# Hybrid gated convolution and multi-head retention block with a normalized output

A Trainium2 kernel in Tile, and a series of changes to it. Each change is traced through the code, then its result is given.

The kernel streams weight blocks of 128 by 2048 through one list `seq`; for each block after the first two, which `pre_norm` loads and splits, `load` brings the raw data in on the sync queue and `cut` splits it into a high and a low F32R part on the scalar and vector engines, and the tensor engine multiplies every block into PSUM banks. Each block streamed by `proj_chunk` yields an evacuation closure that reads its bank, while entries of `marks` place the attention steps of every head between blocks and `bg` feeds in the convolution taps a few at a time. The first six evacuations are held until `token_row` has produced the per-token scale `row` and the `ret` pool has opened in place of `xin`. Tiles of one tag share the slots of their pool in the order in which the code first writes them, and tracked accesses put every wait between the engines. After the heads, the merge gates, the layer norm, the output projection and the final norm finish the 256 rows.

## The inputs

The reference program's inputs, by name, type and shape:

~~~text
x: float32 [1, 256, 2048]
meta_tokens: float32 [16, 2048]
norm_g: float32 [1, 2048]
w_in: float32 [1, 2048, 22528]
conv_w: float32 [1, 31, 2048]
conv_b: float32 [1, 2048]
conv_ln_w: float32 [1, 2048]
conv_ln_b: float32 [1, 2048]
conv_out: float32 [1, 2048, 2048]
ret_gn_w: float32 [1, 4096]
ret_gn_b: float32 [1, 4096]
ret_out: float32 [1, 4096, 2048]
w_out: float32 [1, 2048, 2048]
final_norm_g: float32 [2048]
~~~

## The kernel

This version passes the check below.

~~~python
from contextlib import ExitStack
import numpy as np
import concourse.bass as bass
import concourse.tile as tile
from concourse import mybir
from concourse._compat import with_exitstack
from concourse.masks import make_identity
F32 = mybir.dt.float32
F32R = mybir.dt.float32r
AF = mybir.ActivationFunctionType
ALU = mybir.AluOpType
PSUM = bass.MemoryType.PSUM
P = 128
D = 2048
KT = D // P
NMETA = 16
SEQ = 256
L = NMETA + SEQ
TAPS = 31
PAD = TAPS - 1 - NMETA
HEADS = 8
DV = 512
NB = 16
EPS = 1e-6
A0, B0, G0, Q0, K0, V0, R0, MA0, MB0 = 0, 16, 32, 48, 64, 80, 112, 144, 160
C_CB, C_LW, C_LB, C_GW, C_GB, C_CW = 0, 16, 32, 48, 80, 112
NPAR = C_CW + NB * TAPS
@with_exitstack
def hybrid_kernel(ctx: ExitStack, tc, xt, xrow, xnat, par, fg, cs, dec, win, cout, rout, wout, out):
    nc = tc.nc
    stage = ctx.enter_context(tc.tile_pool(name="stage", bufs=2))
    pers = ctx.enter_context(tc.tile_pool(name="pers", bufs=1))
    tmp = ctx.enter_context(tc.tile_pool(name="tmp", bufs=2))
    accp = ctx.enter_context(tc.tile_pool(name="accp", bufs=4, space=PSUM))
    misc = ctx.enter_context(tc.tile_pool(name="misc", bufs=4, space=PSUM))
    def bank(pool=misc):
        return pool.tile([P, 512], F32, tag="ps", name="ps")
    def split(src, hi, lo):
        nc.scalar.activation(out=hi, in_=src, func=AF.Copy)
        nc.vector.tensor_tensor(out=lo, in0=src, in1=hi.bitcast(F32), op=ALU.subtract)
    seq = []
    def stream(src, use):
        seq.append((src, use))
    LOADS, SPLITS = 3, 3
    raws, parts = {}, {}
    def load(i, pieces=1):
        if i < len(seq):
            raws[i] = stage.tile([P, D], F32, tag="raw", name="raw", bufs=LOADS)
            for c in range(pieces):
                w = slice(c * D // pieces, (c + 1) * D // pieces)
                nc.sync.dma_start(out=raws[i][:, w], in_=seq[i][0][:, w])
    def cut(i, pieces=1):
        if i < len(seq):
            hi = stage.tile([P, D], F32R, tag="whi", name="whi", bufs=SPLITS)
            lo = stage.tile([P, D], F32R, tag="wlo", name="wlo", bufs=SPLITS)
            raw = raws.pop(i)
            for c in range(pieces):
                w = slice(c * D // pieces, (c + 1) * D // pieces)
                split(raw[:, w], hi[:, w], lo[:, w])
            parts[i] = (hi, lo)
    par_sb = pers.tile([P, NPAR], F32, name="par_sb")
    cs_sb = pers.tile([P, 2, L], F32, name="cs_sb")
    idle = pers.tile([P, KT], F32, name="idle")
    nc.gpsimd.memset(idle, 0.0)
    ident = pers.tile([P, P], F32, name="ident")
    make_identity(nc, ident)
    ones = pers.tile([P, P], F32, name="ones")
    nc.gpsimd.memset(ones, 1.0 / D)
    nhalf = pers.tile([P, 4], F32, name="nhalf")
    warm = pers.tile([P, 1], F32, name="warm")
    nc.vector.memset(warm, 0.0)
    nc.scalar.activation(out=warm, in_=warm, func=AF.Sigmoid)
    nc.gpsimd.memset(nhalf, -0.5)
    u_sb = [pers.tile([P, PAD + L], F32, name=f"u{i}") for i in range(2)]
    for u in u_sb:
        nc.gpsimd.memset(u[:, 0:PAD], 0.0)
    def pcol(base, i):
        return par_sb[:, base + i:base + i + 1]
    def rsqrt_cols(dst, src, n, scale):
        t = tmp.tile([P, n], F32, tag="rs", name="rs")
        nc.vector.tensor_scalar(out=t, in0=src, scalar1=scale, scalar2=EPS, op0=ALU.mult, op1=ALU.add)
        nc.gpsimd.tensor_tensor(out=dst, in0=t, in1=nhalf[:, 0:n], op=ALU.pow)
    hn = pers.tile([P, KT, 2, L], F32R, name="hn")
    hn_hi, hn_lo = hn[:, :, 0], hn[:, :, 1]
    c_sb = pers.tile([P, NB, SEQ], F32, tag="cm", name="c_sb")
    yb = pers.tile([P, NB, SEQ], F32, name="yb")
    row = pers.tile([P, L], F32, name="row")
    rcol = pers.tile([P, 3], F32, name="rcol")
    CH = 4
    LAST = L - 32
    xin_cm = tc.tile_pool(name="xin", bufs=1)
    xin = xin_cm.__enter__()
    x_sb = xin.tile([P, KT, L + 1], F32, name="x_sb")
    xr = xin.tile([P, 3, D], F32, name="xr")
    cols = xin.tile([P, 3], F32, name="cols")
    lhs = xin.tile([P, 3, P], F32, name="lhs")
    pst = pers.tile([96, P], F32R, name="pst")
    nc.gpsimd.memset(pst.bitcast(F32), 0.0)
    def warm_up(n):
        ps = bank()
        for _ in range(n):
            nc.tensor.matmul(ps[:, 0:P], lhsT=ident, rhs=ident, start=True, stop=True)
    def pre_norm():
        raw, hi, lo = [], [], []
        for i in range(2):
            raw.append(stage.tile([P, D], F32, tag="raw", name="raw", bufs=LOADS))
            hi.append(stage.tile([P, D], F32R, tag="whi", name="whi", bufs=SPLITS))
            lo.append(stage.tile([P, D], F32R, tag="wlo", name="wlo", bufs=SPLITS))
            parts[i] = (hi[i], lo[i])
        n = KT // CH
        for c in range(CH):
            s = slice(c * n, (c + 1) * n)
            w = slice(c * 512, (c + 1) * 512)
            if c == 0:
                nc.sync.dma_start(out=x_sb[:, 0:2], in_=xt[:, 0:2])
                nc.sync.dma_start(out=raw[0][:, w], in_=seq[0][0][:, w])
                nc.sync.dma_start(out=x_sb[:, 2:n], in_=xt[:, 2:n])
            else:
                nc.sync.dma_start(out=x_sb[:, s], in_=xt[:, s])
                nc.sync.dma_start(out=raw[0][:, w], in_=seq[0][0][:, w])
            nc.sync.dma_start(out=raw[1][:, w], in_=seq[1][0][:, w])
        for i in range(2, LOADS):
            load(i)
        for c in range(CH):
            w = slice(c * 512, (c + 1) * 512)
            for k in range(c * n, (c + 1) * n):
                g = x_sb[:, k, L:L + 1]
                nc.scalar.activation(out=hn_hi[:, k], in_=x_sb[:, k, 0:L], func=AF.Copy, scale=g)
                nc.vector.scalar_tensor_tensor(out=hn_lo[:, k], in0=x_sb[:, k, 0:L], scalar=g,
                                               in1=hn_hi[:, k].bitcast(F32), op0=ALU.mult, op1=ALU.subtract)
            for i in range(2):
                split(raw[i][:, w], hi[i][:, w], lo[i][:, w])
    def first_pair():
        accs = [bank(accp) for _ in range(2)]
        ws = [parts.pop(i) for i in range(2)]
        n = KT // CH
        for c in range(CH):
            for acc, (hi, lo) in zip(accs, ws):
                project(acc, hi, lo, range(c * n, (c + 1) * n))
        return accs
    def load_rows():
        for t in range(3):
            n = P if t < 2 else 32
            nc.sync.dma_start(out=xr[0:n, t], in_=xrow[0:n, t])
    def token_sums():
        nc.gpsimd.memset(cols, 1.0)
        for t in range(3):
            n = P if t < 2 else 32
            nc.scalar.activation(out=xr[0:n, t], in_=xr[0:n, t], func=AF.Square, accum_out=cols[0:n, t:t + 1])
        rsqrt_cols(rcol, cols, 3, 1.0 / D)
        for t in range(3):
            nc.vector.tensor_copy(out=lhs[:, t], in_=rcol[:, t:t + 1].broadcast_to([P, P]))
        for c in range(1, 3):
            nc.gpsimd.dma_start(out=rcol[32 * c:32 * c + 32, 2:3], in_=rcol[0:32, 2:3])
    def last32(pool, a, n):
        t = pool.tile([P, n, 3, 32], F32, tag="rt1", name="last")
        for c in range(3):
            nc.scalar.copy(out=t[:, :, c], in_=a[:, :, LAST:L])
        return t.rearrange("p n c t -> p n (c t)")
    def token_row():
        rps = bank()
        for t in range(2):
            nc.tensor.matmul(rps[:, t * P:(t + 1) * P], lhsT=lhs[:, t], rhs=ident, start=True, stop=True)
        nc.tensor.matmul(rps[:, 2 * P:L], lhsT=lhs[0:32, 2], rhs=ident[0:32, 16:32], start=True, stop=True)
        nc.vector.tensor_copy(out=row, in_=rps[:, 0:L])
    def scale_tables():
        nc.vector.tensor_tensor(out=cs_sb, in0=cs_sb, in1=row.unsqueeze(1).broadcast_to([P, 2, L]), op=ALU.mult)
    def project(acc, hi, lo, ks=range(KT)):
        for k in ks:
            w = hi[:, k * P:(k + 1) * P]
            nc.tensor.matmul(acc[:, 0:L], lhsT=w, rhs=hn_hi[:, k], start=(k == 0), stop=False)
            nc.tensor.matmul(acc[:, 0:L], lhsT=w, rhs=hn_lo[:, k], start=False, stop=False)
        for k in ks:
            nc.tensor.matmul(acc[:, 0:L], lhsT=lo[:, k * P:(k + 1) * P], rhs=hn_hi[:, k],
                             start=False, stop=(k == KT - 1))
    def project_wide(acc, hi, lo, a):
        both = acc.rearrange("p (h t) -> p h t", h=2)
        for k in range(KT):
            if k == KT - 1:
                for j in range(KT):
                    nc.tensor.matmul(acc[:, 0:SEQ], lhsT=lo[:, j * P:(j + 1) * P], rhs=a[:, j, 0],
                                     start=False, stop=False)
            nc.tensor.matmul(both, lhsT=hi[:, k * P:(k + 1) * P], rhs=a[:, k], start=(k == 0), stop=(k == KT - 1))
    def halves(acc, out):
        t = tmp.tile([P, SEQ], F32, tag="half", name="half")
        nc.scalar.copy(out=t, in_=acc[:, SEQ:])
        nc.vector.tensor_tensor(out=out, in0=acc[:, 0:SEQ], in1=t, op=ALU.add)
    def contract(acc, hi, lo, a_hi, a_lo, kts, col):
        n = len(kts)
        for j, k in enumerate(kts):
            nc.tensor.matmul(acc, lhsT=hi[:, k, col], rhs=a_hi[:, k], start=(j == 0), stop=False)
            nc.tensor.matmul(acc, lhsT=hi[:, k, col], rhs=a_lo[:, k], start=False, stop=False)
        for j, k in enumerate(kts):
            nc.tensor.matmul(acc, lhsT=lo[:, k, col], rhs=a_hi[:, k], start=False, stop=(j == n - 1))
    HELD = 6
    seen = [2]
    def proj_chunk(blk, n, evac):
        def use(hi, lo, acc=None):
            if acc is not None:
                return lambda: evac(acc)
            acc = bank(misc if 4 <= seen[0] <= HELD else accp)
            seen[0] += 1
            if n == L:
                project(acc, hi, lo)
            else:
                project_wide(acc, hi, lo, hn[:, :, :, NMETA:])
            return lambda: evac(acc)
        stream(win[blk], use)
    bg = []
    ret = None
    st = {}
    def conv_ops(h):
        ops = []
        for t in range(TAPS):
            def op(t=t):
                for j in range(2):
                    blk = 2 * h + j
                    u, c = u_sb[j], c_sb[:, blk]
                    w = pcol(C_CW, blk * TAPS + t)
                    if t == 0:
                        nc.scalar.activation(out=c, in_=u[:, 0:SEQ], func=AF.Identity, scale=w, bias=pcol(C_CB, blk))
                    else:
                        nc.vector.scalar_tensor_tensor(out=c, in0=u[:, t:t + SEQ], scalar=w, in1=c,
                                                       op0=ALU.mult, op1=ALU.add)
            ops.append(op)
        return ops
    def head(h):
        s = {}
        st[h] = s
        def sig_b(j):
            def f(acc):
                t = ret.tile([P, L], F32, tag="sgb", name="sgb", bufs=2)
                s["b", j] = t
                nc.vector.tensor_tensor(out=t, in0=acc[:, 0:L], in1=row, op=ALU.mult)
                nc.scalar.activation(out=t, in_=t, func=AF.Sigmoid)
                nc.vector.tensor_tensor(out=t, in0=t, in1=row, op=ALU.mult)
            return f
        def glu(j):
            def f(acc):
                nc.vector.tensor_tensor(out=u_sb[j][:, PAD:], in0=acc[:, 0:L], in1=s["b", j], op=ALU.mult)
                if j == 1:
                    bg.extend(conv_ops(h))
            return f
        def rot(which, j, n):
            def f(acc):
                t = ret.tile([P, 2, n], F32, tag=f"rt{j}", name=f"rt{j}")
                s[which, j] = t
                if n == SEQ:
                    x = tmp.tile([P, SEQ], F32, tag="sg", name="sg")
                    halves(acc, x)
                    acc = x
                nc.vector.tensor_tensor(out=t, in0=acc[:, 0:n].unsqueeze(1).broadcast_to([P, 2, n]),
                                        in1=cs_sb[:, :, L - n:], op=ALU.mult)
                if j == 1:
                    t0, t1 = s[which, 0], t
                    r = ret.tile([P, 2, n], F32, tag=which + "r", name=which + "r")
                    nc.vector.tensor_tensor(out=r[:, 0], in0=t0[:, 0], in1=t1[:, 1], op=ALU.subtract)
                    nc.vector.tensor_tensor(out=r[:, 1], in0=t1[:, 0], in1=t0[:, 1], op=ALU.add)
                    hi = ret.tile([P, 2, n], F32R, tag=which + "hi", name=which + "hi")
                    lo = ret.tile([P, 2, n], F32R, tag=which + "lo", name=which + "lo")
                    split(r, hi, lo)
                    s[which] = (r, hi, lo)
            return f
        def val(j):
            def f(acc):
                if j == 0:
                    s["v"] = ret.tile([P, 4, L], F32, tag="vT", name="vT")
                nc.scalar.copy(out=s["v"][:, j], in_=acc[:, 0:L])
            return f
        def gate(j):
            def f(acc):
                if j == 0:
                    s["g"] = ret.tile([P, 4, SEQ], F32, tag="gs", name="gs")
                g, t = s["g"][:, j], tmp.tile([P, SEQ], F32, tag="sg", name="sg")
                halves(acc, g)
                nc.vector.tensor_tensor(out=g, in0=g, in1=row[:, NMETA:], op=ALU.mult)
                nc.scalar.activation(out=t, in_=g, func=AF.Sigmoid)
                nc.vector.tensor_tensor(out=g, in0=g, in1=t, op=ALU.mult)
            return f
        for j in range(2):
            proj_chunk(B0 + 2 * h + j, L, sig_b(j))
        for j in range(2):
            proj_chunk(A0 + 2 * h + j, L, glu(j))
        if h:
            ret_out_chunks(h - 1)
        for j in range(2):
            proj_chunk(Q0 + 2 * h + j, SEQ, rot("q", j, SEQ))
        for j in range(2):
            proj_chunk(K0 + 2 * h + j, L, rot("k", j, L))
        for j in range(4):
            proj_chunk(V0 + 4 * h + j, L, val(j))
        for j in range(4):
            proj_chunk(R0 + 4 * h + j, SEQ, gate(j))
    def scores(h):
        s = st[h]
        dec_sb = ret.tile([P, 528], F32, tag="dec", name="dec")
        nc.scalar.dma_start(out=dec_sb, in_=dec[h])
        q_r, q_hi, q_lo = s["q"]
        k_r, k_hi, k_lo = s["k"]
        ps = bank()
        for j in range(2):
            o = ps[:, j * SEQ:(j + 1) * SEQ]
            jc = slice(j * P, (j + 1) * P)
            for t in range(2):
                nc.tensor.matmul(o, lhsT=k_hi[:, t, jc], rhs=q_hi[:, t], start=(t == 0), stop=False)
                nc.tensor.matmul(o, lhsT=k_hi[:, t, jc], rhs=q_lo[:, t], start=False, stop=False)
                nc.tensor.matmul(o, lhsT=k_lo[:, t, jc], rhs=q_hi[:, t], start=False, stop=(t == 1))
        ps2 = bank()
        last = last32(ret, k_r, 2)
        for t in range(2):
            nc.tensor.matmul(ps2[0:96, 0:16], lhsT=last[:, t], rhs=q_r[:, t, SEQ - 16:SEQ],
                             start=(t == 0), stop=(t == 1))
        p = ret.tile([P, 512], F32, tag="rt0", name="p")
        for j in range(2):
            c = slice(j * SEQ, (j + 1) * SEQ)
            nc.vector.scalar_tensor_tensor(out=p[:, c], in0=ps[:, c], scalar=rcol[:, j:j + 1], in1=dec_sb[:, c],
                                           op0=ALU.mult, op1=ALU.mult)
        hi = ret.tile([P, 512], F32R, tag="phi", name="phi")
        lo = ret.tile([P, 512], F32R, tag="plo", name="plo")
        split(p, hi, lo)
        s["p"] = (hi, lo)
        p2 = ret.tile([96, 16], F32, tag="p2", name="p2")
        nc.vector.scalar_tensor_tensor(out=p2, in0=ps2[0:96, 0:16], scalar=rcol[0:96, 2:3], in1=dec_sb[0:96, 512:528],
                                       op0=ALU.mult, op1=ALU.mult)
        ph = pst[:, P - 16:P]
        nc.scalar.activation(out=ph, in_=p2, func=AF.Copy)
        nc.vector.tensor_tensor(out=ph[64:96], in0=p2[64:96], in1=ph[64:96].bitcast(F32), op=ALU.subtract)
    def values(h):
        s = st[h]
        v = s["v"]
        s["vn"] = []
        for j in range(2):
            ps = bank()
            for b in range(4):
                nc.tensor.transpose(ps[:, b * P:(b + 1) * P], v[:, b, j * P:(j + 1) * P], ident)
            hi = ret.tile([P, DV], F32R, tag=f"vhi{j}", name=f"vhi{j}")
            lo = ret.tile([P, DV], F32R, tag=f"vlo{j}", name=f"vlo{j}")
            split(ps, hi, lo)
            s["vn"].append((hi, lo))
        ps = bank()
        last = last32(ret, v, 4)
        for b in range(4):
            nc.tensor.transpose(ps[0:96, b * P:(b + 1) * P], last[:, b], ident)
        v2 = ret.tile([96, DV], F32R, tag="v2", name="v2")
        nc.scalar.activation(out=v2, in_=ps[0:96], func=AF.Copy)
        nc.vector.tensor_tensor(out=v2[32:64], in0=ps[32:64], in1=v2[32:64].bitcast(F32), op=ALU.subtract)
        s["v2"] = v2
        pe = ret.tile([96, P], F32R, tag="qr", name="pe")
        ve = ret.tile([96, DV], F32R, tag="kr", name="ve")
        for n, (a, b) in enumerate(((0, 0), (0, 1), (1, 0))):
            rows = slice(32 * n, 32 * n + 32)
            nc.scalar.copy(out=pe[rows], in_=s["p"][a][0:32, SEQ:SEQ + P].bitcast(F32))
            nc.scalar.copy(out=ve[rows], in_=s["vn"][1][b][0:32].bitcast(F32))
        s["edge"] = (pe, ve)
    def attend(h):
        s = st[h]
        on = ret.tile([P, 2, DV], F32, tag="on", name="on")
        s["on"] = on
        p_hi, p_lo = s["p"]
        pss = []
        mv = tmp.tile([P, 2, 2], F32, tag="mv", name="mv")
        for i in range(2):
            ps = bank()
            pss.append(ps)
            for j in range(i + 1):
                c = slice(j * SEQ + i * P, j * SEQ + (i + 1) * P)
                vh, vl = s["vn"][j]
                nc.tensor.matmul(ps, lhsT=p_hi[:, c], rhs=vh, start=(j == 0), stop=False)
                nc.tensor.matmul(ps, lhsT=p_hi[:, c], rhs=vl, start=False, stop=False)
                nc.tensor.matmul(ps, lhsT=p_lo[:, c], rhs=vh, start=False, stop=False)
            a, b = (pst, s["v2"]) if i else s["edge"]
            nc.tensor.matmul(ps, lhsT=a, rhs=b, start=False, stop=True)
            bs = tmp.tile([P, 6], F32, tag="bs", name="bs")
            nc.vector.bn_stats(out=bs, in_=ps)
            nc.vector.bn_aggr(out=mv[:, i], in_=bs)
        rs = tmp.tile([P, 2], F32, tag="rst", name="rst")
        rsqrt_cols(rs, mv[:, :, 1], 2, 1.0)
        sh = tmp.tile([P, 2], F32, tag="sh", name="sh")
        nc.vector.scalar_tensor_tensor(out=sh, in0=mv[:, :, 0], scalar=-1.0, in1=rs, op0=ALU.mult, op1=ALU.mult)
        for i in range(2):
            nc.scalar.activation(out=on[:, i], in_=pss[i], func=AF.Identity, scale=rs[:, i:i + 1],
                                 bias=sh[:, i:i + 1])
    def gated(h):
        s = st[h]
        z = ret.tile([P, 4, SEQ], F32, tag="vT", name="z")
        for pair in range(2):
            ps = bank()
            for b in range(2):
                for i in range(2):
                    o = b * SEQ + i * P
                    vb = 2 * pair + b
                    nc.tensor.transpose(ps[:, o:o + P], s["on"][:, i, vb * P:(vb + 1) * P], ident)
            for b in range(2):
                vb = 2 * pair + b
                nc.scalar.activation(out=z[:, vb], in_=ps[:, b * SEQ:(b + 1) * SEQ], func=AF.Identity,
                                     scale=pcol(C_GW, 4 * h + vb), bias=pcol(C_GB, 4 * h + vb))
        nc.vector.tensor_tensor(out=z, in0=z, in1=s["g"], op=ALU.mult)
        hi = ret.tile([P, 4, SEQ], F32R, tag="zhi", name="zhi")
        lo = ret.tile([P, 4, SEQ], F32R, tag="zlo", name="zlo")
        split(z, hi, lo)
        s["z"] = (hi, lo)
    def ret_out_chunks(h):
        for g in range(4):
            def use(hi, lo, g=g):
                z_hi, z_lo = st[h]["z"]
                hi = hi.rearrange("p (k c) -> p k c", k=4)
                lo = lo.rearrange("p (k c) -> p k c", k=4)
                for half in range(2):
                    acc = bank(accp)
                    for b in range(2):
                        col = (2 * half + b) * P
                        contract(acc[:, b * SEQ:(b + 1) * SEQ], hi, lo, z_hi, z_lo, range(4), slice(col, col + P))
                    y = yb[:, 4 * g + 2 * half:4 * g + 2 * half + 2]
                    a = acc.rearrange("p (b t) -> p b t", b=2)
                    if h == 0:
                        nc.scalar.copy(out=y, in_=a)
                    else:
                        nc.vector.tensor_tensor(out=y, in0=a, in1=y, op=ALU.add)
            stream(rout[4 * h + g], use)
    marks = {}
    pos = 0
    for h in range(HEADS):
        base = len(seq)
        head(h)
        ex = 4 if h else 0
        marks.setdefault(base + 10 + ex, []).append(lambda h=h: scores(h))
        marks.setdefault(base + 13 + ex, []).append(lambda h=h: values(h))
        marks.setdefault(base + 15 + ex, []).append(lambda h=h: attend(h))
        marks.setdefault(base + 17 + ex, []).append(lambda h=h: gated(h))
    fin = {}
    def sig_of(acc, t):
        halves(acc, t)
        nc.vector.tensor_tensor(out=t, in0=t, in1=row[:, NMETA:], op=ALU.mult)
        nc.scalar.activation(out=t, in_=t, func=AF.Sigmoid)
    def merge_b(d):
        def f(acc):
            t = tmp.tile([P, SEQ], F32, tag="sg", name="sg")
            sig_of(acc, t)
            nc.vector.tensor_tensor(out=yb[:, d], in0=yb[:, d], in1=t, op=ALU.mult)
        return f
    def open_final():
        ret_cm.__exit__(None, None, None)
        fp = ctx.enter_context(tc.tile_pool(name="fin", bufs=1))
        fin["pool"] = fp
        fin["s"] = fp.tile([P, NB, 2, SEQ], F32R, tag="s", name="s")
    def ln_sums():
        csum = fin["csum"] = fin["pool"].tile([P, SEQ], F32, tag="lng", name="csum", bufs=2)
        nc.vector.tensor_reduce(out=csum, in_=c_sb.rearrange("p b t -> p t b"), op=ALU.add, axis=mybir.AxisListType.X)
    def ln_stats():
        fp = fin["pool"]
        csum = fin["csum"]
        ps = bank()
        nc.tensor.matmul(ps[:, 0:SEQ], lhsT=ones, rhs=csum, start=True, stop=True)
        mu = fp.tile([P, SEQ], F32, tag="lny", name="mu", bufs=2)
        nc.scalar.copy(out=mu, in_=ps[:, 0:SEQ])
        var = fp.tile([P, 2, 4, SEQ], F32, tag="m1", name="var")
        vacc, sq = var[:, 0], var[:, 1]
        for g in range(4):
            c = c_sb[:, 4 * g:4 * g + 4]
            nc.vector.tensor_tensor(out=c, in0=c, in1=mu.unsqueeze(1).broadcast_to([P, 4, SEQ]), op=ALU.subtract)
            if g == 0:
                nc.scalar.activation(out=vacc, in_=c, func=AF.Square)
            else:
                nc.scalar.activation(out=sq, in_=c, func=AF.Square)
                nc.vector.tensor_tensor(out=vacc, in0=vacc, in1=sq, op=ALU.add)
        vsum = fp.tile([P, SEQ], F32, tag="lns", name="vsum", bufs=2)
        nc.vector.tensor_reduce(out=vsum, in_=vacc.rearrange("p b t -> p t b"), op=ALU.add, axis=mybir.AxisListType.X)
        fin["vsum"] = vsum
    def ln_rstd():
        fp, vsum = fin["pool"], fin["vsum"]
        ps = bank()
        cols = fp.tile([P, 2], F32, name="vcols")
        for t in range(2):
            nc.tensor.matmul(ps[:, 2 * t:2 * t + 2], lhsT=vsum[:, t * P:(t + 1) * P], rhs=ones[:, 0:2],
                             start=True, stop=True)
        nc.vector.tensor_copy(out=cols, in_=ps[:, 0:4].rearrange("p (t x) -> p t x", x=2)[:, :, 0])
        rs = fp.tile([P, 2], F32, name="vrs")
        rsqrt_cols(rs, cols, 2, 1.0)
        vl = fin["vl"] = fp.tile([P, 2, P], F32, tag="lng", name="vl", bufs=2)
        for t in range(2):
            nc.vector.tensor_copy(out=vl[:, t], in_=rs[:, t:t + 1].broadcast_to([P, P]))
    def ln_row():
        fp = fin["pool"]
        ps2 = bank()
        for t in range(2):
            nc.tensor.matmul(ps2[:, t * P:(t + 1) * P], lhsT=fin["vl"][:, t], rhs=ident, start=True, stop=True)
        vrow = fp.tile([P, SEQ], F32, name="vrow")
        nc.scalar.copy(out=vrow, in_=ps2[:, 0:SEQ])
        fin["row"] = vrow
    def conv_gate(b):
        def f(acc):
            fp = fin["pool"]
            g = fp.tile([P, SEQ], F32, tag="lng", name="lng", bufs=2)
            halves(acc, g)
            nc.vector.tensor_tensor(out=g, in0=g, in1=row[:, NMETA:], op=ALU.mult)
            t = tmp.tile([P, SEQ], F32, tag="sg", name="sg")
            nc.scalar.activation(out=t, in_=g, func=AF.Sigmoid)
            nc.vector.tensor_tensor(out=g, in0=g, in1=t, op=ALU.mult)
            y = fp.tile([P, SEQ], F32, tag="lny", name="lny", bufs=2)
            nc.vector.tensor_tensor(out=y, in0=c_sb[:, b], in1=fin["row"], op=ALU.mult)
            nc.scalar.activation(out=y, in_=y, func=AF.Identity, scale=pcol(C_LW, b), bias=pcol(C_LB, b))
            sg = fp.tile([P, SEQ], F32, tag="lns", name="lns", bufs=2)
            nc.scalar.activation(out=sg, in_=y, func=AF.Sigmoid)
            nc.vector.tensor_tensor(out=y, in0=y, in1=sg, op=ALU.mult)
            nc.vector.tensor_tensor(out=y, in0=y, in1=g, op=ALU.mult)
            split(y, fin["s"][:, b, 0], fin["s"][:, b, 1])
        return f
    def merge_a(d):
        def f(acc):
            t = tmp.tile([P, SEQ], F32, tag="sg", name="sg")
            sig_of(acc, t)
            fin["ma", d] = t
        return f
    def conv_out_use(d):
        def use(hi, lo):
            if d == 0:
                fin["m"] = [pool.tile([P, NB, SEQ], F32R, tag=tag, name=f"m{i}")
                            for i, (pool, tag) in enumerate(((pers, "cm"), (fin["pool"], "m1")))]
            acc = bank(accp)
            project_wide(acc, hi, lo, fin["s"])
            t = fin["ma", d]
            y = fin["pool"].tile([P, SEQ], F32, tag="lny", name="ya", bufs=2)
            halves(acc, y)
            nc.vector.tensor_tensor(out=t, in0=y, in1=t, op=ALU.mult)
            nc.vector.tensor_tensor(out=yb[:, d], in0=yb[:, d], in1=t, op=ALU.add)
            split(yb[:, d], fin["m"][0][:, d], fin["m"][1][:, d])
        return use
    def out_mm(kg, t, hi, lo, acc, cols=slice(0, 512)):
        m_hi, m_lo = fin["m"]
        ts = slice(t * P, (t + 1) * P)
        hi = hi.rearrange("p (k c) -> p k c", k=4)
        lo = lo.rearrange("p (k c) -> p k c", k=4)
        for k in range(4):
            kk = 4 * kg + k
            nc.tensor.matmul(acc, lhsT=m_hi[:, kk, ts], rhs=hi[:, k, cols], start=(kk == 0), stop=False)
            nc.tensor.matmul(acc, lhsT=m_lo[:, kk, ts], rhs=hi[:, k, cols], start=False, stop=False)
        for k in range(4):
            kk = 4 * kg + k
            nc.tensor.matmul(acc, lhsT=m_hi[:, kk, ts], rhs=lo[:, k, cols], start=False, stop=(kk == KT - 1))
    def residual(cg, t, n, acc, cols=slice(0, 512)):
        cols = slice(cg * 512 + cols.start, cg * 512 + cols.stop)
        h = fin["h"][:, t, cols]
        nc.vector.tensor_tensor(out=h, in0=acc, in1=h, op=ALU.add)
        nc.scalar.activation(out=acc, in_=h, func=AF.Square, accum_out=fin["ss"][:, t, n:n + 1])
        if cg < 3:
            nc.vector.tensor_tensor(out=h, in0=h, in1=fin["fg"][:, cols], op=ALU.mult)
    HALF = [slice(n * SEQ, (n + 1) * SEQ) for n in range(2)]
    def out_chunk(cg, kg):
        def use(hi, lo):
            if kg == 0:
                fin["o"] = [bank(accp) for _ in range(3 if cg == 3 else 2)]
            o = fin["o"]
            if cg < 3:
                for t in range(2):
                    out_mm(kg, t, hi, lo, o[t])
                    if kg == 3:
                        residual(cg, t, cg, o[t])
            elif kg == 2:
                fin["held"] = (hi, lo)
            else:
                todo = [(2, *fin["held"]), (3, hi, lo)] if kg == 3 else [(kg, hi, lo)]
                for k, a, b in todo:
                    out_mm(k, 0, a, b, o[0])
                if kg == 3:
                    residual(cg, 0, 3, o[0])
                    finish(0, 4)
                for n, cols in enumerate(HALF):
                    for k, a, b in todo:
                        out_mm(k, 1, a, b, o[1 + n][:, 0:SEQ], cols)
                    if kg == 3:
                        residual(cg, 1, 3 + n, o[1 + n][:, 0:SEQ], cols)
                if kg == 3:
                    finish(1, 5)
        return use
    def finish(t, n):
        fp, h = fin["pool"], fin["h"]
        tot = fp.tile([P, 2], F32, name=f"tot{t}")
        nc.vector.tensor_reduce(out=tot[:, 0:1], in_=fin["ss"][:, t, 0:n - 1], op=ALU.add, axis=mybir.AxisListType.X)
        nc.vector.tensor_scalar(out=tot[:, 0:1], in0=tot[:, 0:1], scalar1=1.0 / D, scalar2=EPS, op0=ALU.mult,
                                op1=ALU.add)
        nc.vector.scalar_tensor_tensor(out=tot[:, 1:2], in0=fin["ss"][:, t, n - 1:n], scalar=1.0 / D, in1=tot[:, 0:1],
                                       op0=ALU.mult, op1=ALU.add)
        rs = fp.tile([P, 1], F32, name=f"frs{t}")
        nc.gpsimd.tensor_tensor(out=rs, in0=tot[:, 1:2], in1=nhalf[:, 0:1], op=ALU.pow)
        rows = slice(t * P, (t + 1) * P)
        for c in range(4):
            cols = slice(c * 512, (c + 1) * 512)
            x = h[:, t, cols]
            if c < 2:
                nc.scalar.activation(out=x, in_=x, func=AF.Copy, scale=rs)
            elif c == 2:
                nc.vector.tensor_scalar_mul(x, x, rs)
            else:
                nc.vector.scalar_tensor_tensor(out=x, in0=x, scalar=rs, in1=fin["fg"][:, cols], op0=ALU.mult,
                                               op1=ALU.mult)
        for c in (2, 0, 3, 1):
            cols = slice(c * 512, (c + 1) * 512)
            queue = nc.scalar if t and c == 1 else nc.sync
            queue.dma_start(out=out[rows, cols], in_=h[:, t, cols])
    def load_tail():
        fp = fin["pool"]
        tail = fp.tile([P, 3, D], F32, tag="s", name="tail")
        fin["h"], fin["fg"] = tail[:, 0:2], tail[:, 2]
        nc.scalar.dma_start(out=fin["h"], in_=xnat)
        nc.scalar.dma_start(out=fin["fg"], in_=fg.partition_broadcast(P))
        fin["ss"] = fp.tile([P, 2, 5], F32, name="ss")
    mbt = {}
    def merge_b_store(d):
        def f(acc):
            mbt[d] = ret.tile([P, SEQ], F32, tag=("qr", "kr", "rt0", "rt1")[d], name=f"mb{d}")
            sig_of(acc, mbt[d])
        return f
    def merge_b_apply():
        for d in range(4):
            nc.vector.tensor_tensor(out=yb[:, d], in0=yb[:, d], in1=mbt[d], op=ALU.mult)
    for d in range(4):
        proj_chunk(MB0 + d, SEQ, merge_b_store(d))
    ret_out_chunks(HEADS - 1)
    marks.setdefault(len(seq), []).append(lambda: (merge_b_apply(), open_final()))
    marks.setdefault(len(seq) + 1, []).append(ln_sums)
    marks.setdefault(len(seq) + 4, []).append(ln_stats)
    marks.setdefault(len(seq) + 9, []).append(ln_rstd)
    marks.setdefault(len(seq) + 11, []).append(ln_row)
    for d in range(4, NB):
        proj_chunk(MB0 + d, SEQ, merge_b(d))
    for b in range(NB):
        proj_chunk(G0 + b, SEQ, conv_gate(b))
    proj_chunk(MA0, SEQ, merge_a(0))
    for d in range(NB):
        if d + 1 < NB:
            proj_chunk(MA0 + d + 1, SEQ, merge_a(d + 1))
        stream(cout[d], conv_out_use(d))
    marks.setdefault(len(seq), []).append(load_tail)
    for cg in range(4):
        for kg in range(4):
            stream(wout[4 * cg + kg], out_chunk(cg, kg))
    warm_up(12)
    pre_norm()
    held = []
    pair = first_pair()
    for i in range(len(seq)):
        load(i + LOADS)
        if i == 1:
            nc.sync.dma_start(out=cs_sb, in_=cs)
        elif i == 2:
            load_rows()
        elif i == 3:
            nc.sync.dma_start(out=par_sb, in_=par)
        cut(i + SPLITS - 1)
        for f in marks.get(i, []):
            f()
        if i == HELD:
            for evac in held[4:]:
                evac()
        for _ in range(3 if i < 16 else 2):
            if bg:
                bg.pop(0)()
        evac = seq[i][1](None, None, pair[i]) if i < 2 else seq[i][1](*parts.pop(i))
        if i < HELD:
            held.append(evac)
        elif evac:
            evac()
        if i == HELD - 3:
            token_sums()
        elif i == HELD - 1:
            token_row()
            xin_cm.__exit__(None, None, None)
            ret_cm = tc.tile_pool(name="ret", bufs=1)
            ret = ret_cm.__enter__()
            for evac in held[:4]:
                evac()
            scale_tables()
def _tables():
    f = np.float32
    half = 128
    inv = (f(1.0) / np.power(f(10000.0), np.linspace(0.0, 1.0, half, dtype=f))).astype(f)
    ang = np.arange(L, dtype=f)[None, :] * inv[:, None]
    cs = np.stack([np.cos(ang), np.sin(ang)], axis=1).astype(f)
    dec = np.zeros((HEADS, P, 528), f)
    i = np.arange(NMETA, L)
    for h in range(HEADS):
        lg = np.log1p(-(2.0 ** (-5.0 - h)))
        dist = i[None, :] - np.arange(L)[:, None]
        m = np.where(dist >= 0, np.exp(lg * np.maximum(dist, 0)), 0.0) / 16.0
        dec[h, :, 0:256] = m[0:128]
        dec[h, :, 256:512] = m[128:256]
        for c in range(3):
            dec[h, 32 * c + 16:32 * c + 32, 512:528] = m[256:272, 240:256]
    return cs, dec
def _layout(x, meta_tokens, norm_g, w_in, conv_w, conv_b, conv_ln_w, conv_ln_b, conv_out,
            ret_gn_w, ret_gn_b, ret_out, w_out, final_norm_g):
    def chan(v):
        return np.asarray(v).reshape(-1, P).T
    x = np.asarray(x)[0]
    full = np.concatenate([np.asarray(meta_tokens), x], axis=0)
    xt = np.concatenate([full.reshape(L, KT, P).transpose(2, 1, 0), chan(norm_g[0])[:, :, None]], axis=2)
    xrow = np.zeros((P, 3, D), full.dtype)
    xrow[:, 0], xrow[:, 1], xrow[0:32, 2] = full[0:P], full[P:2 * P], full[L - 32:]
    xnat = x.reshape(2, P, D).transpose(1, 0, 2)
    cw = np.asarray(conv_w)[0].reshape(TAPS, NB, P).transpose(2, 1, 0).reshape(P, NB * TAPS)
    par = np.concatenate([chan(conv_b[0]), chan(conv_ln_w[0]), chan(conv_ln_b[0]),
                          chan(ret_gn_w[0]), chan(ret_gn_b[0]), cw], axis=1)
    w = np.asarray(w_in)[0].reshape(KT, P, 176, P)
    win = np.empty((176, P, KT, P), w.dtype)
    win[:Q0] = w[:, :, :Q0].transpose(2, 1, 0, 3)
    qk = w[:, :, Q0:V0].reshape(KT, P, 16, P, 2)
    win[Q0:V0] = qk.transpose(2, 4, 1, 0, 3).reshape(32, P, KT, P)
    win[V0:] = w[:, :, V0:].transpose(2, 1, 0, 3)
    cout = np.asarray(conv_out)[0].reshape(KT, P, NB, P).transpose(2, 1, 0, 3)
    rout = np.asarray(ret_out)[0].reshape(HEADS, 4, P, 4, 512).transpose(0, 3, 2, 1, 4)
    wout = np.asarray(w_out)[0].reshape(4, 4, P, 4, 512).transpose(3, 0, 2, 1, 4)
    cs, dec = _tables()
    return {
        "xt": xt, "xrow": xrow, "xnat": xnat, "par": par, "fg": np.asarray(final_norm_g).reshape(1, D), "cs": cs, "dec": dec,
        "win": win.reshape(176, P, D), "cout": cout.reshape(NB, P, D), "rout": rout.reshape(32, P, D),
        "wout": wout.reshape(16, P, D),
    }
def kernel(**inputs):
    import concourse.bacc as bacc
    from concourse.bass_utils import run_bass_kernel_spmd as run
    nc = bacc.Bacc("TRN2", target_bir_lowering=False, num_devices=1)
    arrays, args = {}, []
    for name, a in _layout(**inputs).items():
        a = np.ascontiguousarray(a)
        arrays[f"in_{name}_dram"] = a
        args.append(nc.dram_tensor(f"in_{name}_dram", a.shape, mybir.dt.from_np(a.dtype), kind="ExternalInput").ap())
    o = nc.dram_tensor("out_0_dram", (SEQ, D), F32, kind="ExternalOutput").ap()
    with tile.TileContext(nc) as tc:
        hybrid_kernel(tc, *args, o)
    r = run(nc, [arrays], core_ids=[0])
    return r.results[0]["out_0_dram"].reshape(1, SEQ, D)
~~~

## The check

Each version is built for the chip and then run in the instruction-level simulator with its race detector on. The run must end, and the outputs must be finite and agree with the reference within bounds. A version can fail by a data race (a PSUM bank conflict among them), a semaphore race, a deadlock, NaN or inf, wrong values, a read of memory that it has not written, or a refusal by the build. The simulator fills memory that was never written with NaN and refuses most reads of bytes that still belong to an earlier tile. Tile gives a tile its slot at its first write; tiles of one tag take their slots in the order in which the code first writes them, while other ready work may be reordered; a deadlock over slots is found when the kernel is built.

## Change 1, to the kernel above

~~~diff
--- before.py
+++ after.py
@@ -281,12 +281,11 @@
             proj_chunk(B0 + 2 * h + j, L, sig_b(j))
         for j in range(2):
             proj_chunk(A0 + 2 * h + j, L, glu(j))
+        for which, base, n in (("q", Q0, SEQ), ("k", K0, L))[::1 if h else -1]:
+            for j in range(2):
+                proj_chunk(base + 2 * h + j, n, rot(which, j, n))
         if h:
             ret_out_chunks(h - 1)
-        for j in range(2):
-            proj_chunk(Q0 + 2 * h + j, SEQ, rot("q", j, SEQ))
-        for j in range(2):
-            proj_chunk(K0 + 2 * h + j, L, rot("k", j, L))
         for j in range(4):
             proj_chunk(V0 + 4 * h + j, L, val(j))
         for j in range(4):
~~~

The change streams the query and key chunks ahead of `ret_out_chunks(h - 1)`, and for the first head puts the key chunks before the query chunks. Two things are to be checked: whether `attend(h - 1)` has read `pe` and `ve` before `rot` of head `h` writes the `qr` and `kr` slots, and whether the banks evacuated through `held[4:]` match the `which` and `n` of their closures.

Head 0 has 16 chunks and later heads 20, and `attend` is marked at `base + 15 + ex`, so `attend(h - 1)` runs one iteration before head `h` begins. Its matmul on `s["edge"]` is the only reader of `pe` and `ve`. Head `h` first writes a `qr` tile in `rot("q", 1)` at its chunk 5 and a `kr` tile in `rot("k", 1)` at chunk 7. Each tag has one slot, passed on when that matmul is done, and the matmul needs nothing from head `h`. `ret_out_chunks(h - 1)` now sits at chunks 8 to 11; `gated(h - 1)` sets its `z` at chunk 1.

For head 0 the step of -1 makes chunks 4 and 5 the keys. `rot(which, j, n)` is called while the list is built, so each closure keeps its own `which` and `n`. `project` fills `acc[:, 0:L]`, and `rot` with `n` of 272 reads those columns without `halves`. Chunks 6 and 7 pair `project_wide` with `halves`. The key pair finishes with `rt0` and `rt1` before the query pair takes them, and `scores(0)` at 10 finds both.

Verdict: it passes the check.

Result: the version passed the check.

## Change 2, to the kernel above

~~~diff
--- before.py
+++ after.py
@@ -163,7 +163,6 @@
             nc.tensor.matmul(rps[:, t * P:(t + 1) * P], lhsT=lhs[:, t], rhs=ident, start=True, stop=True)
         nc.tensor.matmul(rps[:, 2 * P:L], lhsT=lhs[0:32, 2], rhs=ident[0:32, 16:32], start=True, stop=True)
         nc.vector.tensor_copy(out=row, in_=rps[:, 0:L])
-    def scale_tables():
         nc.vector.tensor_tensor(out=cs_sb, in0=cs_sb, in1=row.unsqueeze(1).broadcast_to([P, 2, L]), op=ALU.mult)
     def project(acc, hi, lo, ks=range(KT)):
         for k in ks:
@@ -198,7 +197,7 @@
         def use(hi, lo, acc=None):
             if acc is not None:
                 return lambda: evac(acc)
-            acc = bank(misc if 4 <= seen[0] <= HELD else accp)
+            acc = bank(accp if seen[0] < 4 or seen[0] >= HELD else misc)
             seen[0] += 1
             if n == L:
                 project(acc, hi, lo)
@@ -607,13 +606,16 @@
     mbt = {}
     def merge_b_store(d):
         def f(acc):
-            mbt[d] = ret.tile([P, SEQ], F32, tag=("qr", "kr", "rt0", "rt1")[d], name=f"mb{d}")
+            if d % 2 == 0:
+                mbt["pair"] = ret.tile([P, 2, SEQ], F32, tag=("rt0", "rt1", "qr", "kr")[d // 2], name=f"mb{d}")
+            mbt[d] = mbt["pair"][:, d % 2]
             sig_of(acc, mbt[d])
         return f
     def merge_b_apply():
-        for d in range(4):
+        for d in range(EARLY):
             nc.vector.tensor_tensor(out=yb[:, d], in0=yb[:, d], in1=mbt[d], op=ALU.mult)
-    for d in range(4):
+    EARLY = 8
+    for d in range(EARLY):
         proj_chunk(MB0 + d, SEQ, merge_b_store(d))
     ret_out_chunks(HEADS - 1)
     marks.setdefault(len(seq), []).append(lambda: (merge_b_apply(), open_final()))
@@ -649,9 +651,6 @@
         cut(i + SPLITS - 1)
         for f in marks.get(i, []):
             f()
-        if i == HELD:
-            for evac in held[4:]:
-                evac()
         for _ in range(3 if i < 16 else 2):
             if bg:
                 bg.pop(0)()
@@ -667,9 +666,8 @@
             xin_cm.__exit__(None, None, None)
             ret_cm = tc.tile_pool(name="ret", bufs=1)
             ret = ret_cm.__enter__()
-            for evac in held[:4]:
+            for evac in held:
                 evac()
-            scale_tables()
 def _tables():
     f = np.float32
     half = 128
~~~

The change scales `cs_sb` inside `token_row`, runs all `held` evacuations at `HELD - 1`, moves one accumulator to `accp`, and stores eight early merge gates in paired `ret` tiles. Two things are to be checked: whether `attend(HEADS - 1)` has read `pe` and `ve` before `merge_b_store` writes the `qr` and `kr` slots, and whether every `yb[:, d]` is multiplied by its gate exactly once.

Head 7 has 20 chunks, and `attend(7)` is marked at `base + 19`, its last one. Its matmul on `s["edge"]` is the only reader of `pe` and `ve`. The early gates start at `base + 20` and take their tags by `d // 2`: `rt0` for 0 and 1, `rt1` for 2 and 3, `qr` for 4 and 5, `kr` for 6 and 7. The `qr` slot is first rewritten at `base + 24` and the `kr` slot at `base + 26`, each after the earlier tile's matmul has released it. This place holds.

`ret_out_chunks(HEADS - 1)` completes all 16 blocks of `yb`, and then `merge_b_apply` multiplies `yb[:, d]` by `mbt[d]` for `d` from 0 to 7, since `EARLY` is 8. The later loop still reads `for d in range(4, NB):` and streams `merge_b(d)`, which for `d` from 4 to 7 projects `win[MB0 + d]` again, forms the same sigmoid and multiplies `yb[:, d]` once more.

Blocks 4, 5, 6 and 7 therefore carry the square of their gate. `out_mm` contracts over all 16 blocks, so the wrong retention term enters every output column.

Verdict: it gives wrong values.

Result: the version gave wrong values.

~~~text
output 0 (1, 256, 2048): relative error 7.996e-02 (under 2e-2 is asked for); farthest at (0, 209, 539): -0.06082199141383171 for -1.1916121244430542
~~~

## Change 3, to the kernel above

~~~diff
--- before.py
+++ after.py
@@ -163,7 +163,6 @@
             nc.tensor.matmul(rps[:, t * P:(t + 1) * P], lhsT=lhs[:, t], rhs=ident, start=True, stop=True)
         nc.tensor.matmul(rps[:, 2 * P:L], lhsT=lhs[0:32, 2], rhs=ident[0:32, 16:32], start=True, stop=True)
         nc.vector.tensor_copy(out=row, in_=rps[:, 0:L])
-    def scale_tables():
         nc.vector.tensor_tensor(out=cs_sb, in0=cs_sb, in1=row.unsqueeze(1).broadcast_to([P, 2, L]), op=ALU.mult)
     def project(acc, hi, lo, ks=range(KT)):
         for k in ks:
@@ -198,7 +197,7 @@
         def use(hi, lo, acc=None):
             if acc is not None:
                 return lambda: evac(acc)
-            acc = bank(misc if 4 <= seen[0] <= HELD else accp)
+            acc = bank(accp if seen[0] < 4 or seen[0] >= HELD else misc)
             seen[0] += 1
             if n == L:
                 project(acc, hi, lo)
@@ -649,9 +648,6 @@
         cut(i + SPLITS - 1)
         for f in marks.get(i, []):
             f()
-        if i == HELD:
-            for evac in held[4:]:
-                evac()
         for _ in range(3 if i < 16 else 2):
             if bg:
                 bg.pop(0)()
@@ -667,9 +663,8 @@
             xin_cm.__exit__(None, None, None)
             ret_cm = tc.tile_pool(name="ret", bufs=1)
             ret = ret_cm.__enter__()
-            for evac in held[:4]:
+            for evac in held:
                 evac()
-            scale_tables()
 def _tables():
     f = np.float32
     half = 128
~~~

The change scales `cs_sb` inside `token_row`, runs all six `held` evacuations at `i == HELD - 1`, and takes the accumulator of chunk `HELD` from `accp` instead of `misc`. Two things are to be checked: whether `cs_sb` is loaded and scaled by `row` exactly once before `rot` reads it, and whether the `accp` slot for chunk `HELD` is released by an evacuation that does not depend on that chunk.

`cs_sb` is filled by one DMA at `i == 1`. Its only other writer is the multiply that now ends `token_row`, which is called once, at `i == HELD - 1`. That multiply reads the DMA's data and the `row` written on the line before, so tracked accesses order it behind both. The six `held` closures follow in the same branch, after `ret` is opened, and the two `rot` closures among them read `cs_sb` after the multiply. Later `rot` calls only read it.

The four `accp` slots hold the two banks of `first_pair` and those of chunks 2 and 3. Chunks 4 and 5, at `seen[0]` of 4 and 5, use `misc`, where with `warm_up` and `rps` they make four tiles for four slots. Chunk 6 has `seen[0]` of 6 and opens the fifth `accp` tile.

It can take the first bank once `sig_b(0)` has read it. That read needs `row` and an `sgb` tile; `row` comes from `rps` and the token sums, and `ret` needs only the finished `xin` tiles. None of these needs chunk 6, so the slot comes free.

Verdict: it passes the check.

Result: the version passed the check.
